# A change to a kernel

A Trainium2 kernel in Tile. Each change is traced through the code before it is run; then its result is given, and at the end why.

## The inputs

From the reference program:

~~~python
D_MODEL = 1024
BATCH = 1
SEQ = 256
DEPTH = 2
HEAD_DIM = 64
NSA_Q_HEADS = 6
NSA_KV_HEADS = 2
NSA_HPG = NSA_Q_HEADS // NSA_KV_HEADS
NSA_WIDTH = NSA_Q_HEADS * HEAD_DIM
N_BRANCH = 3
NSA_KV_COLS = N_BRANCH * 2 * NSA_KV_HEADS * HEAD_DIM
CMP_BLOCK = 32
CMP_STRIDE = 16
CMP_HIDDEN = 64
SEL_BLOCK = 64
SEL_TOP_N = 16
WINDOW = 512
FORCE_SCORE = 1.0e4
GLA_HEADS = 6
GLA_DK = 32
GLA_DV = 64
GLA_WIDTH = GLA_HEADS * GLA_DV
GLA_GATE_RANK = 16
GLA_GATE_NORM = 16.0
GLA_CHUNK = 64
POOL_WINDOWS = (2, 4, 8, 16)
POOL_GROUPS = 4
POOL_GROUP = 64
POOL_WIDTH = POOL_GROUPS * POOL_GROUP
MIX_WIDTH = NSA_WIDTH + GLA_WIDTH + POOL_WIDTH
SPLIT_SIZES = (NSA_WIDTH, NSA_KV_COLS, NSA_Q_HEADS * N_BRANCH,
               GLA_HEADS * GLA_DK, GLA_HEADS * GLA_DK, GLA_WIDTH, GLA_GATE_RANK, GLA_WIDTH,
               POOL_WIDTH)
P_IN = sum(SPLIT_SIZES)
D_FF = 4 * D_MODEL
ROPE_THETA = 500000.0
ROPE_DIM = HEAD_DIM // 4
Q_BLOCK = 128
SEL_Q_BLOCK = 32
LN_EPS = 1e-5
CONV_A = 4
def setup_inputs(seed=0):
    out = dict(first_inputs(seed))
    for name, value in second_inputs(seed + 1).items():
        if name != "x":
            out[name + "_2"] = value
    return out
def setup_inputs(seed=0):
    import zlib
    import numpy as np
    out = dict(_drawn_inputs(seed))
    spreads = {}
    factors = {'gla_b_gate': 8.0,
     'gla_norm_g': 8.0,
     'pool_scale': 8.0,
     'l0_lru_b_a_2': 39.829,
     'l0_lru_b_x_2': 8.0,
     'l0_ffn_conv_b_2': 5.399,
     'l1_ssm_conv_b_2': 7.753,
     'l1_ffn_conv_b_2': 8.0,
     'cmp_pos': 4.088}
    for name, (base, spread) in spreads.items():
        noise = np.random.default_rng([zlib.crc32(name.encode()), seed]).standard_normal(out[name].shape)
        drawn = base * np.exp(spread * noise) if base else spread * noise
        out[name] = __import__('jax').numpy.asarray(drawn.astype(out[name].dtype))
    for name, factor in factors.items():
        out[name] = (out[name] * factor).astype(out[name].dtype)
    return out
~~~

## The kernel

This version passes the check below. Parts that the changes do not touch are left out, as marked.

~~~python
from contextlib import ExitStack
import numpy as np
import concourse.bass as bass
import concourse.tile as tile
from concourse import mybir
F32 = mybir.dt.float32
F32R = mybir.dt.float32r
U32 = mybir.dt.uint32
AF = mybir.ActivationFunctionType
OP = mybir.AluOpType
AX = mybir.AxisListType
PSUM = bass.MemoryType.PSUM
L = 2
D = 1024
T1 = 256
NEG = -1.0e30
ALPHA = float(4.0 ** 0.25)
LN_EPS = 1e-5
WARM = 12
EPS = 1e-6
def _fm_chunks(w, per):
    k, m = w.shape
    n = m // (128 * per)
    a = w.reshape(k // 128, 128, n, per, 128)
    return np.ascontiguousarray(a.transpose(2, 1, 3, 0, 4)).reshape(n, 128, -1)
def _row_chunks(w, nk):
    k, m = w.shape
    a = w.reshape(k // (128 * nk), nk, 128, m)
    return np.ascontiguousarray(a.transpose(0, 2, 1, 3)).reshape(k // (128 * nk), 128, -1)
def _cols(v):
    return np.ascontiguousarray(np.asarray(v).reshape(-1, 128).T)
OFF = np.cumsum([0, 384, 768, 18, 192, 192, 384, 16, 384, 256])
# ... lines 33 to 46 left out
TM, FMC = _w_in_groups()
TMC = [len(g) for g in TM]
# ... lines 49 to 114 left out
def view(ap, off, dims):
    return bass.AP(tensor=ap.tensor, offset=ap.offset + off, ap=[list(ap.ap[0])] + [list(d) for d in dims])
def weights(a):
    def all_(name, piece=1024):
        for i in range(a[name].shape[0]):
            yield name, i, piece
# ... lines 121 to 149 left out
class Kern:
    def __init__(self, ctx, tc, a, vecs, nvec):
        self.ctx, self.tc, self.nc, self.a, self.vecs = ctx, tc, tc.nc, a, vecs
        E = ctx.enter_context
        self.const = E(tc.tile_pool(name="const", bufs=1))
        self.wraw = E(tc.tile_pool(name="wraw", bufs=3))
        self.whl = E(tc.tile_pool(name="whl", bufs=5))
        self.pp = E(tc.tile_pool(name="pp", bufs=1, space=PSUM))
        self.gi = 0
        self.nvec = nvec
        self.epst = {}
        self.order, self.raws = weights(a), []
    def tables(self, name, behind=None):
        with self.tc.issue_after(behind.ins) if behind else ExitStack():
            self.nc.scalar.preload_act_table_set(name)
    def eps(self, v):
        if v not in self.epst:
            t = self.const.tile([128, 1], F32, name=f"c{len(self.epst)}")
            self.nc.vector.memset(t, v)
            self.epst[v] = t
        return self.epst[v]
    def cload(self, name, pool=None, eng=None):
        ap = self.a[name]
        t = (pool or self.const).tile(list(ap.shape), F32, name=name)
        (eng or self.nc.sync).dma_start(t, ap)
        return t
    def v(self, name, k=0, p=128):
        o = self.vecs[name] + k
        return self.vec[0:p, o:o + 1]
    BANKS = {"mm": 2, "a": 2, "b": 1, "c": 1, "d": 2}
    GEMM = ("mm", "mm", "a", "a", "b", "c")
    def bank(self, tag="d"):
        return self.pp.tile([128, 512], F32, tag=tag, bufs=self.BANKS[tag], name=tag)
    def mbank(self):
        return self.bank("mm")
    def gbank(self):
        self.gi += 1
        return self.bank(self.GEMM[self.gi % len(self.GEMM)])
    def wchunk(self, ap, piece=1024):
        key, out = self.ready
        assert key == (ap.tensor.name, ap.offset, piece), (key, ap.tensor.name, ap.offset, piece)
        self.advance()
        return out
    def fetch(self):
        nxt = next(self.order, None)
        if nxt:
            name, i, piece = nxt
            ap = self.a[name][i]
            n = ap.shape[-1]
            raw = self.wraw.tile([128, 2048], F32, tag="raw", name="raw")
            self.dma = self.nc.sync.dma_start(raw[:, :n], ap)
            self.raws.append(((ap.tensor.name, ap.offset, piece), raw, n, piece))
    def advance(self):
# ... lines 203 to 207 left out
        for s in range(0, n, piece):
            h = self.whl.tile([128, 1024], F32R, tag="wh", name="wh")[:, :piece]
            l = self.whl.tile([128, 1024], F32R, tag="wl", name="wl")[:, :piece]
# ... lines 211 to 215 left out
    def warm(self, n, x, behind=None):
        with self.tc.issue_after(behind.ins) if behind else ExitStack():
            d = self.bank()
            for _ in range(n):
                self.nc.tensor.matmul(d[:, 0:128], lhsT=x, rhs=x, start=True, stop=True)
    def mm3(self, out, lh, ll, rh, rl, first, last, **kw):
        mm = self.nc.tensor.matmul
        mm(out, lhsT=lh, rhs=rh, start=first, stop=False, **kw)
        mm(out, lhsT=lh, rhs=rl, start=False, stop=False, **kw)
        self.pe = mm(out, lhsT=ll, rhs=rh, start=False, stop=last, **kw)
    def split(self, xh, xl, x):
        self.nc.scalar.activation(xh, x, AF.Copy)
        self.nc.vector.tensor_tensor(xl, x, xh, op=OP.subtract)
    def layernorm(self, pool, h, g, b, xh, xl, after=None, nd=7):
        nc = self.nc
        V, A = nc.vector, nc.scalar
        nt = lambda name: pool.tile([128, 272], F32, name=name, tag=name, bufs=1)[:, :256]
        z0 = nt("z0")
        csb = pool.tile([128, 272], F32R, name="c", tag="u", bufs=2)[:, :256]
        acc = pool.tile([128, 512], F32, name="acc2", tag="acc2", bufs=1)
        state = {}
        def first(k, y):
            if k == 0:
                V.scalar_tensor_tensor(z0, h[:, 0], ALPHA, y, op0=OP.mult, op1=OP.add)
                cp = self.bank()
                nc.tensor.matmul(cp[:, :256], lhsT=self.ones, rhs=z0, start=True, stop=True)
                A.activation(csb, cp[:, :256], AF.Copy, scale=1.0 / 128)
                V.tensor_tensor(h[:, 0], z0, csb, op=OP.subtract)
            else:
                V.scalar_tensor_tensor(h[:, k], h[:, k], ALPHA, y, op0=OP.mult, op1=OP.add)
        def shift(o):
            nc.tensor.matmul(o, lhsT=self.minus, rhs=csb, start=False, stop=True)
        def add(k, y):
            V.tensor_tensor(h[:, k], y, h[:, k], op=OP.add)
        def stats(k):
            sq = pool.tile([128, 272], F32, name="sq", tag="sq", bufs=3)[:, :256]
# ... lines 252 to 294 left out
    def first_block(self, h, after, late):
        with ExitStack() as c:
            E, tc = c.enter_context, self.tc
            self.c1 = E(tc.tile_pool(name="c1", bufs=1))
            xh, xl = (x[:, :, 0:256] for x in self.X)
            nc = self.nc
            z = self.c1.tile([128, 6, 128], F32, name="azero")
# ... lines 302 to 309 left out
            self.vec = self.c1.tile([128, self.nvec[0]], F32, name="vec1")
            nc.sync.dma_start(self.vec, self.a["vec1"])
            self.k1 = k
            def consts(*names):
                for n in names:
                    k[n] = self.cload(n, self.c1)
            self.minus = self.c1.tile([128, 128], F32R, name="minus")
            nc.scalar.activation(self.minus, self.ident, AF.Copy, scale=-1.0)
            self.consts = [lambda: consts("rope", "rst", "icnt"), lambda: consts("ones64", "nmask", "gmask"), late]
            self.S = self.c1.tile([64, 3, 3, 128], F32, name="S")
            nc.gpsimd.memset(self.S, 0.0)
            self.upad = self.c1.tile([128, 2, 272], F32, name="upad")
            nc.gpsimd.memset(self.upad, 0.0)
            for l in range(L):
                with ExitStack() as c2:
                    self.p1 = c2.enter_context(tc.tile_pool(name="p1", bufs=1))
                    self.w1 = c2.enter_context(tc.tile_pool(name="w1", bufs=2))
                    self.mix1(l, h, xh, xl)
                with ExitStack() as c2:
                    self.p1 = c2.enter_context(tc.tile_pool(name="p1f", bufs=1))
                    self.w1 = c2.enter_context(tc.tile_pool(name="w1f", bufs=2))
                    self.ffn1(l, h, xh, xl, after)
    def mix1(self, l, h, xh, xl):
# ... lines 333 to 335 left out
        V, A = nc.vector, nc.scalar
        sm = p1.tile([128, 64 + 64 + 256 + 192], F32, name="sml", tag="sml", bufs=1)
        (nc.scalar if l else nc.sync).dma_start(sm, a[f"sm{l}"])
        cw1 = p1.tile([128, 2, 16, 64], F32, name="cw1", tag="cw1", bufs=1)
# ... lines 340 to 342 left out
        def stage(i):
            if l == 0:
                with self.tc.issue_after(self.dma.ins):
                    self.consts[i]()
                    if i == 1:
                        cw(nc.sync)
        w2, pos, pw, wg2 = sm[:, 0:64], sm[:, 64:128], sm[:, 128:384], sm[0:16, 384:576]
        def tok(n, evac):
            C = TMC[n]
# ... lines 352 to 368 left out
        def fm(n, evac):
            (wh, wl), = self.wchunk(a[f"winf{l}"][n])
            ps = self.mbank()[:, :256]
            for k in range(8):
                s = slice(k * 128, k * 128 + 128)
                self.mm3(ps, wh[:, s], wl[:, s], xh[:, k], xl[:, k], k == 0, k == 7)
            evac(ps)
        def rope(x):
            tab = k1["rope"]
            ra = w1.tile([128, 2, 6, 16], F32, name="ra", tag="ra", bufs=1)
            rb = w1.tile([128, 2, 6, 16], F32, name="rb", tag="rb", bufs=1)
            cosb = view(tab, 0, [[32, 2], [0, 6], [1, 16]])
            sa = view(tab, 16, [[32, 2], [0, 6], [1, 8]])
            sb = view(tab, 24, [[32, 2], [0, 6], [1, 8]])
            V.tensor_tensor(ra, x[:, :, :, 0:16], cosb, op=OP.mult)
            V.tensor_tensor(rb[:, :, :, 0:8], x[:, :, :, 8:16], sa, op=OP.mult)
            V.tensor_tensor(rb[:, :, :, 8:16], x[:, :, :, 0:8], sb, op=OP.mult)
            V.tensor_tensor(x[:, :, :, 0:16], ra, rb, op=OP.add)
        def to_T(dst, src):
            for j in range(3):
                b = self.bank()
                for t in range(2):
                    tr(b[:, t * 128:t * 128 + 128], src[:, t, 2 * j:2 * j + 2].rearrange("p a b -> p (a b)"))
                A.activation(dst[:, j], b[:, :256], AF.Copy)
        mh = p1.tile([128, 8, 256], F32R, name="mh", tag="mh")
        ml = p1.tile([128, 8, 256], F32R, name="ml", tag="ml")
        qsb = p1.tile([128, 2, 6, 64], F32, name="qsb", tag="tb")
        gsb = p1.tile([128, 2, 34], F32, name="gsb", tag="gsb")
        qT = p1.tile([128, 3, 256], F32, name="qT", tag="qT")
        def ev_q(t, ps):
            A.activation(qsb[:, t].rearrange("p a b -> p (a b)"), ps[:, :384], AF.Copy)
            V.tensor_copy(gsb[:, t], ps[:, 384:418])
        tok(1, ev_q)
        stage(0)
        glT = p1.tile([16, 256], F32, name="glT", tag="glT")
# ... lines 404 to 407 left out
        gq = p1.tile([64, 3, 256], F32, name="gq", tag="gq")
        gk = p1.tile([64, 3, 256], F32, name="gk", tag="gk")
        for p in range(3):
            def ev(ps, p=p):
                A.activation(gq[:, p], ps[0:64], AF.Copy)
                A.activation(gk[:, p], ps[64:128], AF.Copy)
            fm(1 + p, ev)
        stage(1)
        G = self.gla_front(l, gq, gk, glT, wg2)
        rope(qsb)
        to_T(qT, qsb)
        sg = p1.tile([128, 2, 18], F32, name="sg", tag="sg")
# ... lines 420 to 422 left out
        pl = p1.tile([128, 2, 256], F32, name="pl", tag="pl")
        ic = k1["icnt"].rearrange("p (a b) -> p a b", a=2)
        for p in range(2):
            u = up[:, p]
            fm(7 + p, lambda ps, u=u: A.activation(u[:, 16:], ps, AF.Copy))
            s2, s4, s8 = (w1.tile([128, 512], F32, name="P", tag="P", bufs=3) for _ in range(3))
# ... lines 429 to 442 left out
            t = w1.tile([128, 256], F32, name="pm", tag="og")
# ... lines 444 to 446 left out
        ksb = p1.tile([128, 2, 6, 64], F32, name="ksb", tag="gos")
        tok(0, lambda t, ps: A.activation(ksb[:, t].rearrange("p a b -> p (a b)"), ps[:, :384], AF.Copy))
        rope(ksb)
        kT = p1.tile([128, 3, 256], F32, name="kT", tag="kT")
        to_T(kT, ksb)
        vcT = p1.tile([128, 256], F32, name="vcT", tag="vcT")
        fm(0, lambda ps: A.activation(vcT, ps, AF.Copy))
        tb = [p1.tile([128, 16, 2, 15], F32, name=f"tb{j}", tag=f"tb{j}") for j in range(2)]
# ... lines 455 to 466 left out
        hx = w1.tile([128, 30], F32, name="hx", tag="hx")
        hu = w1.tile([128, 30], F32, name="hu", tag="hu")
# ... lines 469 to 482 left out
        kc = p1.tile([128, 15], F32, name="kc", tag="kc")
        vc = p1.tile([15, 128], F32, name="vc", tag="vc")
        A.activation(kc, cb[:, 0:15], AF.Copy)
        A.activation(vc, vb[0:15, 0:128], AF.Copy)
        vsb = p1.tile([128, 2, 256], F32, name="vsb", tag="vsb")
        tok(2, lambda t, ps: A.activation(vsb[:, t], ps[:, :256], AF.Copy))
        gv = p1.tile([128, 2, 384], F32, name="gv", tag="tb")
        tok(3, lambda t, ps: A.activation(gv[:, t], ps[:, :384], AF.Copy))
        gos = p1.tile([128, 3, 256], F32, name="gos", tag="gos")
        self.gla_back(l, G, gv, gos)
        self.nsa(l, qT, kT, kc, vsb, vc, sg, mh, ml)
        big = p1.tile([128, 2048], F32, name="big", tag="cw1")
        gs = big[:, 0:768].rearrange("p (a t) -> p a t", a=3)
        for p in range(3):
            og = w1.tile([128, 256], F32, name="og", tag="og")
# ... lines 498 to 504 left out
        def last(m, o):
            add(m, o)
            stats(m)
# ... lines 508 to 524 left out
    def ffn1(self, l, h, xh, xl, after):
        nc, a, p1, w1 = self.nc, self.a, self.p1, self.w1
        V, A = nc.vector, nc.scalar
        hh = p1.tile([128, 32, 256], F32R, name="hh", tag="hh")
        hl = p1.tile([128, 32, 256], F32R, name="hl", tag="hl")
        def relu2(m, o):
            r = w1.tile([128, 256], F32, name="r", tag="r")
            v = w1.tile([128, 256], F32, name="v", tag="v")
            A.activation(r, o, AF.Relu)
            V.tensor_tensor(v, r, r, op=OP.mult)
            self.split(hh[:, m], hl[:, m], v)
# ... lines 536 to 562 left out
    def sigm_from_neg(self, out, nx):
        A = self.nc.scalar
        A.activation(out, nx, AF.Exp)
        A.activation(out, out, AF.Ln, bias=1.0)
        A.activation(out, out, AF.Exp, scale=-1.0)
    def nsa(self, l, qT, kT, kc, vsb, vc, sg, mh, ml):
# ... lines 569 to 572 left out
        for t in range(2):
            W = 128 * (t + 1)
            q = slice(t * 128, t * 128 + 128)
            P = w1.tile([128, 6, 15], F32, name="pc", tag="pc")
# ... lines 577 to 583 left out
            m = w1.tile([128, 6], F32, name="cm", tag="cm")
# ... lines 585 to 594 left out
            for g in range(2):
# ... lines 596 to 598 left out
                cT = w1.tile([15, 384], F32, name="cT", tag="cT", bufs=1)
# ... lines 600 to 602 left out
            for h in range(3):
                for g in range(2):
# ... lines 605 to 607 left out
                    P = w1.tile([128, 512], F32, name="P", tag="P", bufs=3)
                    m = w1.tile([128, 2], F32, name="m2", tag="m2", bufs=4)
                    sm = w1.tile([128, 2], F32, name="s2", tag="s2", bufs=4)
# ... lines 611 to 625 left out
                    PT = w1.tile([128, 512], F32, name="PT", tag="PT", bufs=2)
# ... lines 627 to 634 left out
    def gla_front(self, l, gq, gk, glT, wg2):
        nc, p1, w1, k1 = self.nc, self.p1, self.w1, self.k1
        mm, V, A = nc.tensor.matmul, nc.vector, nc.scalar
        x = p1.tile([64, 3, 256], F32, name="gx", tag="ta")
        y = p1.tile([64, 3, 256], F32, name="gy", tag="gy")
        e = p1.tile([64, 3, 256], F32, name="ge", tag="ge")
        kt = p1.tile([128, 2, 192], F32, name="gkt", tag="gkt")
        dc = p1.tile([64, 3, 4], F32, name="dc", tag="dc")
# ... lines 643 to 669 left out
    def gla_back(self, l, G, gv, gos):
# ... lines 671 to 673 left out
        S = self.S
# ... lines 675 to 689 left out
        for t in range(2):
# ... lines 691 to 712 left out
            sq = w1.tile([128, 3, 128], F32, name="gsq", tag="gsq", bufs=1)
# ... lines 714 to 722 left out
NF = 22
SLOPES = [float(2.0 ** (-8.0 * (i + 1) / 16)) for i in range(16)]
def prep2(i, add, vec):
# ... lines 726 to 772 left out
    vec("dtb", np.tile(g("l1_dt_bias"), 4)[:, None])
    vec("alog", np.tile(g("l1_a_log"), 4)[:, None])
# ... lines 775 to 799 left out
class Kern2(Kern):
    def run(self, out):
        nc, a, tc = self.nc, self.a, self.tc
        E = self.ctx.enter_context
        st = E(tc.tile_pool(name="st", bufs=1))
        self.nrm = E(tc.tile_pool(name="nrm", bufs=1))
        h = st.tile([128, 8, T2], F32, name="h")
        self.X = [st.tile([128, 8, T2], F32R, name=n) for n in ("xh", "xl")]
# ... lines 808 to 816 left out
        v2 = st.tile([128, self.nvec[1]], F32, name="vec2")
        def late():
            nc.sync.dma_start(h[:, :, 0:16], a["metaT"].rearrange("p (k t) -> p k t", k=8))
            nc.sync.dma_start(v2, a["vec2"])
        w = self.vecs["mix_pre_norm0"]
        after, done = self.prenorm(h, lambda k: v2[:, w + k:w + k + 1], 0)
        self.first_block(x, after, late)
        self.vec = v2
        self.yn = E(tc.tile_pool(name="p2", bufs=1)).tile([128, 8, T2], F32, name="yn")
        wv = lambda name: lambda k: self.v(name, k)
        for l in range(2):
# ... lines 828 to 830 left out
            with ExitStack() as c2:
                self.p1 = c2.enter_context(tc.tile_pool(name=f"mx{l}", bufs=1))
                self.w1 = c2.enter_context(tc.tile_pool(name=f"mw{l}", bufs=2))
# ... lines 834 to 839 left out
            with ExitStack() as c2:
                self.p1 = c2.enter_context(tc.tile_pool(name=f"ff{l}", bufs=1))
                self.w1 = c2.enter_context(tc.tile_pool(name=f"fw{l}", bufs=2))
# ... lines 843 to 848 left out
    def rms_rstd(self, sqs, n, N, warm=False):
        nc = self.nc
        st = self.bank()[:, :N]
        for i, s in enumerate(sqs):
            last = nc.tensor.matmul(st, lhsT=self.ones, rhs=s, start=i == 0, stop=i == len(sqs) - 1)
        if warm:
            self.warm(WARM, self.ones, last)
        rs = self.nrm.tile([128, T2], F32, name="rs", tag="rs", bufs=1)[:, :N]
        nc.scalar.activation(rs, st, AF.Ln, scale=1.0 / n, bias=self.eps(EPS))
        self.last = nc.scalar.activation(rs, rs, AF.Exp, scale=-0.5)
        return rs
    def sumsq(self, state, k, x, N):
        nc = self.nc
        sq = self.nrm.tile([128, T2], F32, name="sq", tag="sq", bufs=3)[:, :N]
        nc.scalar.activation(sq, x, AF.Square)
        if k == 0:
            state["a"] = sq
        elif k < 7:
            acc = state["a"] if k > 1 else self.nrm.tile([128, T2], F32, name="acc", tag="acc", bufs=1)[:, :N]
            nc.vector.tensor_tensor(acc, state["a"], sq, op=OP.add)
            state["a"] = acc
        else:
            state["s"] = [state["a"], sq]
    def prenorm(self, h, w, lo):
        nc = self.nc
        N = T2 - lo
        state = {}
        def after(k):
            x = h[:, k, lo:]
            nc.scalar.activation(self.X[0][:, k, lo:], x, AF.Copy, scale=w(k))
            nc.vector.scalar_tensor_tensor(self.X[1][:, k, lo:], x, w(k), self.X[0][:, k, lo:], op0=OP.mult, op1=OP.subtract)
            self.sumsq(state, k, x, N)
        return after, lambda: self.rms_rstd(state["s"], D, N)
    def normalized(self, h, w, rs, lo, z, ks=range(8)):
        N = T2 - lo
        for k in ks:
            u = self.nrm.tile([128, T2], F32, name="u", tag="u", bufs=2)[:, :N]
            self.nc.vector.scalar_tensor_tensor(u, h[:, k, lo:], self.v(w, k), rs, op0=OP.mult, op1=OP.mult)
            self.split(z[0][:, k, lo:], z[1][:, k, lo:], u)
    def scaled(self, o, rs):
        N = o.shape[-1]
        t = self.w1.tile([128, T2], F32, name="so", tag="so", bufs=2)[:, :N]
        self.nc.vector.tensor_tensor(t, o, rs, op=OP.mult)
        return t
    def postnorm(self, h, w, lo):
        nc = self.nc
        N = T2 - lo
        y = self.yn
        state = {}
        def feed(k, ps, first=True, last=True):
            if first:
                if last:
                    self.sumsq(state, k, ps, N)
                nc.scalar.activation(y[:, k, :N], ps, AF.Copy, scale=self.v(w, k) if last else 1.0)
            else:
                state["w"] = True
                nc.vector.tensor_tensor(y[:, k, :N], ps, y[:, k, :N], op=OP.add)
                self.sumsq(state, k, y[:, k, :N], N)
        def finish(after):
            rs = self.rms_rstd(state["s"], D, N, True)
            for k in range(8):
                if "w" in state:
                    nc.vector.scalar_tensor_tensor(y[:, k, :N], y[:, k, :N], self.v(w, k), rs, op0=OP.mult, op1=OP.mult)
                else:
                    nc.vector.tensor_tensor(y[:, k, :N], y[:, k, :N], rs, op=OP.mult)
                nc.vector.tensor_tensor(h[:, k, lo:], h[:, k, lo:], y[:, k, :N], op=OP.add)
                after(k)
        return feed, finish
    def gemm_k(self, chunks, M, x, banks):
        nk = 8 // chunks.shape[0]
        for k in range(8):
            if k % nk == 0:
                pcs = self.wchunk(chunks[k // nk], 1024 if M == 512 else M)
            per = pcs[0][0].shape[-1] // M
            wh, wl = pcs[(k % nk) // per]
            for m, ps in enumerate(banks):
                s = slice((k % per) * M + m * 128, (k % per) * M + m * 128 + 128)
                self.mm3(ps, wh[:, s], wl[:, s], x[0][:, k], x[1][:, k], k == 0, k == 7)
    def ffn2(self, l, h, rs, lo, lo2, feed):
        nc, a, p1, w1 = self.nc, self.a, self.p1, self.w1
        V, A = nc.vector, nc.scalar
        N, N2 = T2 - lo, T2 - lo2
        sh = N - N2
        X = [x[:, :, lo:] for x in self.X]
        z = [p1.tile([128, 8, T2], F32R, name=f"fz{i}") for i in range(2)]
        Z = [x[:, :, lo:] for x in z]
        self.tables("gelu_apprx_tanh_and_others", self.last)
        hh = p1.tile([128, NF, T2], F32R, name="hh2", tag="hh2")
        hl = p1.tile([128, NF, T2], F32R, name="hl2", tag="hl2")
        def conv(o, t):
            y = w1.tile([128, T2], F32, name="cv", tag="cv", bufs=4)[:, :N2]
            A.activation(y, o[:, sh:], AF.Identity, scale=self.v(f"fcw2{l}", t), bias=self.v(f"fcb{l}", t))
            for j in (1, 2):
                z = max(0, j - sh)
                if j == 1:
                    y1 = w1.tile([128, T2], F32, name="cv1", tag="cv1", bufs=2)[:, :N]
# ... lines 945 to 950 left out
        def gated(j, og, ou):
            g = conv(og, j)
            u = conv(ou, NF + j)
            self.last = A.activation(g, g, AF.Gelu_apprx_tanh)
            V.tensor_tensor(u, g, u, op=OP.mult)
            self.split(hh[:, j, :N2], hl[:, j, :N2], u)
# ... lines 957 to 960 left out
        NU = 13
# ... lines 962 to 975 left out
        for m in range(8):
            o = self.gbank()[:, :N2]
            A_ = [(p, list(range(i * 8, i * 8 + 8))) for i, p in enumerate(self.wchunk(a[f"fdna{l}"][m]))] if m % 2 == 0 else []
            if m % 2 == 0:
                bp = self.wchunk(a[f"fdnb{l}"][m // 2], 768)
            B_ = [(bp[m % 2], list(range(16, 22)))]
            if m % 2:
                A_ = [(p, list(range(i * 8, i * 8 + 8))) for i, p in enumerate(self.wchunk(a[f"fdna{l}"][m]))]
# ... lines 984 to 991 left out
    def gemm8(self, chunks, xh, xl, N, sink, bank=None):
        m = 0
        for c in range(chunks.shape[0]):
            for wh, wl in self.wchunk(chunks[c]):
                o = (bank or self.mbank)()[:, :N]
                for k in range(8):
                    s = slice(k * 128, k * 128 + 128)
                    self.mm3(o, wh[:, s], wl[:, s], xh[:, k], xl[:, k], k == 0, k == 7)
                sink(m, o)
                m += 1
    def conv4(self, y, o, pre, t):
        self.nc.scalar.activation(y, o, AF.Identity, scale=self.v(f"{pre}cw3", t), bias=self.v(f"{pre}cb", t))
        for j in (1, 2, 3):
            self.nc.vector.scalar_tensor_tensor(y[:, j:], o[:, :T2 - j], self.v(f"{pre}cw{3 - j}", t), y[:, j:],
                                                op0=OP.mult, op1=OP.add)
    def softplus(self, x, tmp):
        nc = self.nc
        V, A = nc.vector, nc.scalar
        e, w, ln = (tmp[:, i] for i in range(3))
        A.activation(e, x, AF.Abs)
        A.activation(e, e, AF.Exp, scale=-1.0)
        V.tensor_scalar(w, e, 1.0, None, op0=OP.add)
        last = A.activation(ln, w, AF.Ln)
        V.scalar_tensor_tensor(w, w, -1.0, e, op0=OP.add, op1=OP.subtract)
        V.tensor_tensor(ln, ln, w, op=OP.subtract)
        V.scalar_tensor_tensor(x, x, 0.0, ln, op0=OP.max, op1=OP.add)
        return last
    def griffin(self, h, rs, feed):
        nc, a, p1, w1 = self.nc, self.a, self.p1, self.w1
        V, A, mm = nc.vector, nc.scalar, nc.tensor.matmul
        X = self.X
        Z = [p1.tile([128, 8, T2], F32R, name=f"az{i}") for i in range(2)]
# ... lines 1024 to 1026 left out
        gt = p1.tile([128, 8, T2], F32, name="lgt")
        xc = p1.tile([128, 8, T2], F32, name="lxc", tag="lxc")
        tr = p1.tile([128, 8, T2], F32, name="ltr", tag="ltr")
        tt = p1.tile([128, 8, T2], F32, name="ltt")
# ... lines 1031 to 1038 left out
        sp = p1.tile([128, 8], F32, name="lsp")
        o = self.vecs["lam"]
        V.tensor_scalar(sp, self.vec[:, o:o + 8], -1.0, None, op0=OP.mult)
        last = self.softplus(sp, p1.tile([128, 4, 8], F32, name="lst"))
        V.tensor_scalar(sp, sp, -4.0, None, op0=OP.mult)
        hb_ = p1.tile([128, 16], F32, name="lhb")
        o = self.vecs["lba"]
        V.tensor_scalar(hb_, self.vec[:, o:o + 16], 0.5, None, op0=OP.mult)
        ns = p1.tile([128, 18], F32, name="lns")
# ... lines 1048 to 1053 left out
        def lru_gates(k):
            ti = w1.tile([128, T2], F32, name="lti", tag="ll1", bufs=3)
            for j, dst in ((0, tr[:, k]), (1, ti)):
                g = self.bank()[:, :T2]
                w = lw[:, (k * 2 + j) * 128:(k * 2 + j) * 128 + 128]
                mm(g, lhsT=w, rhs=xc[:, k], start=True, stop=True)
                A.activation(dst, g, AF.Tanh, scale=0.5, bias=hb_[:, j * 8 + k:j * 8 + k + 1])
            V.scalar_tensor_tensor(xc[:, k], ti, 1.0, xc[:, k], op0=OP.add, op1=OP.mult)
            return A.activation(tt[:, k], tr[:, k], AF.Tanh, scale=sp[:, k:k + 1], bias=sp[:, k:k + 1])
        def lru(k):
            l1 = w1.tile([128, T2], F32, name="ll1", tag="ll1", bufs=3)
            A.activation(l1, tt[:, k], AF.Ln, scale=-1.0, bias=1.0)
            A.activation(tt[:, k], tt[:, k], AF.Ln, scale=-0.5, bias=self.eps(1e-37))
            V.tensor_tensor(l1, tt[:, k], l1, op=OP.subtract)
            A.activation(l1, l1, AF.Exp, scale=0.5)
            V.tensor_tensor(l1, l1, xc[:, k], op=OP.mult)
            A.activation(tr[:, k], tr[:, k], AF.Exp, scale=sp[:, k:k + 1], bias=sp[:, k:k + 1])
            V.tensor_tensor_scan(l1, tr[:, k], l1, 0.0, op0=OP.mult, op1=OP.add)
            V.tensor_tensor(l1, l1, gt[:, k], op=OP.mult)
            self.split(X[0][:, k], X[1][:, k], l1)
        def ev_x(m, o):
            self.conv4(xc[:, m], o, "l", m)
            self.last = lru_gates(m)
        self.gemm8(a["ain"][2:6], *Z, T2, ev_x, self.gbank)
        kT = p1.tile([128, T2], F32, name="akT")
        vT = p1.tile([128, T2], F32, name="avT")
        qT = p1.tile([128, 8, T2], F32, name="aqT")
        vA = p1.tile([128, 2, 128], F32, name="avA")
        vM = p1.tile([16, 128], F32, name="avM")
        def ev_qkv(m, o):
            if m == 0:
                A.activation(kT[:, 0:128], o[:, 144:272], AF.Copy)
                A.activation(kT[:, 128:256], o[:, 16:144], AF.Copy)
                A.activation(kT[:, 256:272], o[:, 0:16], AF.Copy)
            elif m == 1:
                A.activation(vT, o, AF.Copy)
                b = self.bank()
                for j in range(2):
                    nc.tensor.transpose(b[:, j * 128:j * 128 + 128], vT[:, 16 + 128 * j:144 + 128 * j], self.ident)
                nc.tensor.transpose(b[0:16, 256:384], vT[:, 0:16], self.ident)
                A.activation(vA.rearrange("p a b -> p (a b)"), b[:, 0:256], AF.Copy)
                A.activation(vM, b[0:16, 256:384], AF.Copy)
            else:
                A.activation(qT[:, m - 2], o, AF.Copy, scale=slope[:, 18 + m - 2:19 + m - 2])
        for c in range(5):
            self.gemm8(a["ain"][6 + c:7 + c], *Z, T2, lambda m, o: ev_qkv(2 * c + m, o), self.gbank if c < 3 else None)
            with self.tc.issue_after(self.last.ins):
                if c == 1:
                    self.tables("natural_log_exp_and_others")
                for k in range(2 * c - 2, 2 * c) if c else ():
                    lru(k)
        yb = [p1.tile([128, 8, T2], F32R, name=f"yb{i}", tag=t) for i, t in enumerate(("lxc", "ltr"))]
        qM = p1.tile([128, 8, 16], F32, name="aqM")
        V.tensor_copy(qM, qT[:, :, 0:16])
        def softmax(P, m, hs, nsk, scales):
            n = P.shape[1]
            V.tensor_tensor(m[:, 0, :n], m[:, 0, :n], hs, op=OP.mult)
            V.tensor_tensor(m[:, 0, :n], m[:, 0, :n], nsk, op=OP.min)
            V.tensor_tensor(m[:, 1, :n], m[:, 0, :n], nsk, op=OP.subtract)
            A.activation(m[:, 1, :n], m[:, 1, :n], AF.Exp)
            for i in range(n):
                A.activation(P[:, i], P[:, i], AF.Exp, scale=scales[i], bias=m[:, 0, i:i + 1],
                             accum_out=m[:, 2, i:i + 1])
            V.tensor_tensor(m[:, 2, :n], m[:, 2, :n], m[:, 1, :n], op=OP.add)
            V.reciprocal(m[:, 2, :n], m[:, 2, :n])
        def scores(P, sc, b, m):
            V.tensor_tensor_reduce(P, sc, b, scale=-0.125, scalar=3.0e38, op0=OP.add, op1=OP.min, accum_out=m)
        def attend(blk, kv, hb):
            W = 272 if blk else 144
            k0 = 0 if blk else 128
            q0 = 16 + 128 * blk
            bt = bias[:, 144:416] if blk else bias[:, 0:144]
            kp = slice(kv * 64, kv * 64 + 64)
            P = w1.tile([128, 4, T2], F32, name="aP", tag="aP")[:, :, :W]
            m = w1.tile([128, 3, 4], F32, name="am", tag="am")
            h0 = kv * 8 + hb * 4
            for i in range(4):
                sc = self.bank("a")
                mm(sc[:, :W], lhsT=qT[kp, hb * 4 + i, q0:q0 + 128], rhs=kT[kp, k0:272], start=True, stop=True)
                scores(P[:, i], sc[:, :W], bt, m[:, 0, i:i + 1])
            softmax(P, m, slope[:, h0:h0 + 4], ns[:, h0:h0 + 4], [-s for s in SLOPES[h0:h0 + 4]])
            nb = 2 if blk else 1
            for i in range(4):
                V.tensor_scalar(P[:, i], P[:, i], m[:, 2, i:i + 1], None, op0=OP.mult)
            PT = w1.tile([128, 4, 2, 128], F32, name="aPT", tag="aPT", bufs=1)
            PM = w1.tile([16, 512], F32, name="aPM", tag="aPM")
            pm = self.bank()
            for i in range(4):
                nc.tensor.transpose(pm[0:16, i * 128:i * 128 + 128], P[:, i, 128 * nb:128 * nb + 16], self.ident)
            A.activation(PM, pm[0:16], AF.Copy)
            per = 2 if blk else 4
            for i0 in range(0, 4, per):
                pt = self.bank("b")
                for i in range(per):
                    for j in range(nb):
                        c = (i * nb + j) * 128
                        nc.tensor.transpose(pt[:, c:c + 128], P[:, i0 + i, j * 128:j * 128 + 128], self.ident)
                A.activation(PT[:, i0:i0 + per, 0:nb],
                             pt.rearrange("p (a b c) -> p a b c", a=per, b=nb), AF.Copy)
            o = self.bank("c")
            mm(o[kp], lhsT=vM[:, kp], rhs=PM, start=True, stop=False, skip_group_check=True)
            for i in range(4):
                for j in range(nb):
                    vv = vA[:, (1 - j) if blk else 0, kp]
                    mm(o[kp, i * 128:i * 128 + 128], lhsT=vv, rhs=PT[:, i, j], start=False, stop=j == nb - 1,
                       skip_group_check=True)
            ov = o[kp].rearrange("p (a t) -> p a t", a=4)
            s = slice(hb * 4, hb * 4 + 4)
            self.split(yb[0][kp, s, q0:q0 + 128], yb[1][kp, s, q0:q0 + 128], ov)
        def attend_meta(kv):
            kp = slice(kv * 64, kv * 64 + 64)
            sc = self.bank("a")
            mm(sc[:, 0:16], lhsT=qM[kp].rearrange("p a b -> p (a b)"), rhs=kT[kp, 256:272], start=True, stop=True)
            P = w1.tile([128, 1, 16], F32, name="aPq", tag="aPq")
            m = w1.tile([128, 3, 4], F32, name="am", tag="am")
            scores(P[:, 0], sc[:, 0:16], bias[:, 416:432], m[:, 0, 0:1])
            softmax(P, m, slope[:, 16 + kv:17 + kv], ns[:, 16 + kv:17 + kv], [slope[:, 26 + kv:27 + kv]])
            V.tensor_scalar(P[:, 0], P[:, 0], m[:, 2, 0:1], None, op0=OP.mult)
            pt = self.bank("b")
            nc.tensor.transpose(pt[0:16, 0:128], P[:, 0], self.ident)
            PM = w1.tile([16, 512], F32, name="aPM", tag="aPM")
            A.activation(PM[:, 0:128], pt[0:16, 0:128], AF.Copy)
            o = self.bank("c")
            mm(o[kp, 0:128], lhsT=vM[:, kp], rhs=PM[:, 0:128], start=True, stop=True)
            ov = o[kp, 0:128].rearrange("p (a t) -> p a t", a=8)
            self.split(yb[0][kp, :, 0:16], yb[1][kp, :, 0:16], ov)
        with self.tc.issue_after(self.last.ins):
            for hb in range(2):
                for blk in (1, 0):
                    for kv in range(2):
                        attend(blk, kv, hb)
            for kv in range(2):
                attend_meta(kv)
        self.gemm8(a["aouta"], *X, T2, lambda m, o: feed(m, o, True, False))
        self.gemm8(a["aoutb"], *yb, T2, lambda m, o: feed(m, o, False, True))
    def mamba(self, h, rs, feed):
        nc, a, p1, w1 = self.nc, self.a, self.p1, self.w1
        V, A, mm, tr = nc.vector, nc.scalar, nc.tensor.matmul, nc.tensor.transpose
        X = self.X
        Z = [p1.tile([128, 8, T2], F32R, name=f"sz{i}") for i in range(2)]
        lo = 14
        cut = lambda z: [x[:, :, lo:] for x in z]
        dram = self.ctx.enter_context(self.tc.tile_pool(name="scr", bufs=1, space=bass.MemoryType.DRAM))
        tri = self.cload("stri", p1)
        rst = self.cload("srst", p1)
        mh = [X, Z]
        g0 = [self.bank(t)[:, :T2] for t in ("b", "a", "a", "c", "mm")]
        self.gemm_k(a["bina"], 640, X, g0)
        na = p1.tile([128, 1], F32, name="sna")
        A.activation(na, self.v("alog"), AF.Exp)
        V.tensor_scalar(na, na, -1.0, None, op0=OP.mult)
        dt = p1.tile([128, T2], F32, name="sdt")
        V.tensor_tensor(dt, g0[0], rs, op=OP.mult)
        A.activation(dt, dt, AF.Identity, bias=self.v("dtb"))
        self.last = self.softplus(dt, w1.tile([128, 4, T2], F32, name="sst_", tag="scsb"))
        da = p1.tile([128, T2], F32, name="sda")
        cs = p1.tile([128, T2], F32, name="scs")
        V.tensor_scalar(da, dt, na, None, op0=OP.mult)
        V.tensor_tensor_scan(cs, rst, da, 0.0, op0=OP.mult, op1=OP.add)
        csd = dram.tile([32, T2], F32, name="csd")
        nc.sync.dma_start(csd, cs[0:32])
        lc = p1.tile([32, 2], F32, name="slc")
        V.tensor_copy(lc, view(cs[0:32], 15, [[128, 2]]))
        lcd = dram.tile([32, 2], F32, name="lcd")
        nc.sync.dma_start(lcd, lc)
        V.tensor_copy(cs[32:64], dt[32:64])
        cT = p1.tile([128, 2, 64], F32, name="scT")
        c0 = p1.tile([16, 64], F32, name="sc0")
        b = self.bank("b")
        for c in range(2):
            tr(b[:, c * 64:c * 64 + 64], cs[0:64, 16 + 128 * c:144 + 128 * c], self.ident[0:64, 0:64])
        tr(b[0:16, 128:192], cs[0:64, 0:16], self.ident[0:64, 0:64])
        A.activation(cT.rearrange("p a b -> p (a b)"), b[:, 0:128], AF.Copy)
        A.activation(c0, b[0:16, 128:192], AF.Copy)
        bc = lambda h, n, p, inner: bass.AP(tensor=csd.tensor, offset=csd.offset + h * T2, ap=[[0, p]] + inner)
        last = p1.tile([128, 32, 2], F32, name="slast")
        nc.sync.dma_start(last.rearrange("p a b -> p (a b)"), bass.AP(tensor=lcd.tensor, offset=lcd.offset, ap=[[0, 128], [1, 64]]))
        w0 = p1.tile([16, 32], F32, name="sw0")
        wc = p1.tile([128, 32], F32, name="swc")
        dec = p1.tile([128, 32], F32, name="sdec")
        V.tensor_tensor(w0, last[0:16, :, 0], c0[:, 0:32], op=OP.subtract)
        V.tensor_tensor(wc, last[:, :, 1], cT[:, 0, 0:32], op=OP.subtract)
        def conv_silu(dst, o, t):
            y = w1.tile([128, T2], F32, name="scv", tag="scv", bufs=3)
            self.conv4(y, o, "s", t)
            silu(dst, y)
        def silu(dst, x):
            with self.tc.issue_after(self.last.ins):
                self.silus.append(A.activation(dst, x, AF.Silu))
        ssqs = [p1.tile([128, 4, T2], F32, name=f"sssq{i}") for i in range(2)]
        yall = [self.yn, p1.tile([128, 8, T2], F32, name="syb")]
        def mdbank():
            self.gi += 1
            return self.bank("mm" if self.gi % 2 else "d")
        def ends():
            A.activation(w0, w0, AF.Exp)
            A.activation(wc, wc, AF.Exp)
            A.activation(dec, last[:, :, 1], AF.Exp)
            V.tensor_tensor(w0, w0, c0[:, 32:64], op=OP.mult)
            V.tensor_tensor(wc, wc, cT[:, 0, 32:64], op=OP.mult)
        def decays(g):
            csb = w1.tile([128, 4, T2], F32, name="scsb", tag="scsb")
            nc.sync.dma_start(csb, bc(4 * g, 4, 128, [[1, 4 * T2]]))
            e2 = w1.tile([128, 2, T2], F32, name="se2", tag="se2")
            for e in range(2):
                nc.sync.dma_start(e2[e * 64:e * 64 + 64], bc(4 * g + e, 2, 64, [[2 * T2, 2], [1, T2]]))
            with self.tc.issue_after(self.last.ins if g == 1 else self.silus[-1].ins):
                if g != 1:
                    self.tables("natural_log_exp_and_others")
                if g == 5:
                    rstd(0)
                if g == 0:
                    ends()
                A.activation(e2, e2, AF.Exp)
                W = w1.tile([128, 2, 4, 128], F32, name="sW", tag="sW")
                W0 = w1.tile([16, 4, 16], F32, name="sW0", tag="sW0")
                for c in range(2):
                    for i in range(4):
                        A.activation(W[:, c, i], csb[:, i, 16 + 128 * c:144 + 128 * c], AF.Relu, scale=-1.0,
                                     bias=cT[:, c, 4 * g + i:4 * g + i + 1])
                V.tensor_tensor(W0, csb[0:16, :, 0:16], view(c0, 4 * g, [[1, 4], [0, 16]]), op=OP.subtract)
                V.tensor_scalar(W0, W0, 0.0, None, op0=OP.min)
                A.activation(W, W, AF.Exp, scale=-1.0)
                self.last = A.activation(W0, W0, AF.Exp)
            if g:
                self.tables("silu_and_others", self.last)
            self.decay.append((W, W0, e2))
        NORM = range(4, 12)
        def group(g):
            u = X if g < 2 else Z
            yb = yall[g // 4][:, (g % 4) * 2:(g % 4) * 2 + 2]
            B = w1.tile([128, T2], F32, name="sB", tag="sB")
            C = w1.tile([128, T2], F32, name="sC", tag="sC")
            x = w1.tile([128, 2, T2], F32, name="sx", tag="sx")
            zz = w1.tile([128, 2, T2], F32, name="szz", tag="szz")
            def sink(m, o):
                if g < 2:
                    o = self.scaled(o, rs[:, T2 - o.shape[-1]:])
                if m == 0:
                    conv_silu(B, o, 16 + g)
                elif m == 1:
                    conv_silu(C, o, 24 + g)
                elif m < 4:
                    conv_silu(x[:, m - 2], o, 2 * g + m - 2)
                else:
                    silu(zz[:, m - 4, lo:], o)
                if g * 6 + m in NORM:
                    self.normalized(h, "mix_pre_norm1", rs, 0, Z, (NORM.index(g * 6 + m),))
                step(6 * g + m)
            if g > 1:
                decays(g)
            if g:
                self.gemm8(a["bin"][3 * g - 2:3 * g], *u, T2, sink, mdbank)
                self.gemm8(a["bin"][3 * g:3 * g + 1], *cut(u), T2 - lo, lambda m, o: sink(4 + m, o), mdbank)
            else:
                for m in range(4):
                    sink(m, g0[m + 1])
                self.gemm8(a["bin"][0:1], *cut(u), T2 - lo, lambda m, o: sink(4 + m, o), mdbank)
                decays(0)
                decays(1)
            stages = ssd(g, B, C, x, zz, yb, *self.decay.pop(0))
            for n in STEPS:
                slots.setdefault(6 * g + 6 + n, []).append(stages)
        STEPS = (0, 1, 3, 4, 5)
        slots = {}
        def step(n):
            with self.tc.issue_after(self.pe.ins):
                for stages in slots.get(n, ()):
                    next(stages, None)
        def ssd(g, B, C, x, zz, yb, W, W0, e2):
            cb = self.bank("b")
            for c in range(2):
                s = slice(16 + 128 * c, 144 + 128 * c)
                mm(cb[:, c * 128:c * 128 + 128], lhsT=B[:, s], rhs=C[:, s], start=True, stop=True)
            mm(cb[0:16, 256:272], lhsT=B[:, 0:16], rhs=C[:, 0:16], start=True, stop=True)
            cm = w1.tile([128, 272], F32, name="scm", tag="scm", bufs=1)
            V.tensor_tensor(cm[:, 0:256].rearrange("p (c l) -> p c l", c=2), cb[:, 0:256].rearrange("p (c l) -> p c l", c=2),
                            view(tri, 0, [[0, 2], [1, 128]]), op=OP.mult)
            V.tensor_tensor(cm[0:16, 256:272], cb[0:16, 256:272], tri[0:16, 0:16], op=OP.mult)
            V.tensor_tensor(W, W, view(cm, 0, [[128, 2], [0, 4], [1, 128]]), op=OP.mult)
            V.tensor_tensor(W0, W0, view(cm[0:16], 256, [[0, 4], [1, 16]]), op=OP.mult)
            yield
            xt = self.bank("a")
            for c in range(2):
                for j in range(2):
                    tr(xt[:, c * 256 + j * 128:c * 256 + j * 128 + 128], x[:, j, 16 + 128 * c:144 + 128 * c], self.ident)
            xd = w1.tile([128, 2, 4, 64], F32, name="sxd", tag="sxd")
            xw = w1.tile([128, 4, 64], F32, name="sxw", tag="sxw")
            x4 = xt.rearrange("p (c h d) -> p c h d", c=2, h=4)
            V.tensor_tensor(xd, x4, view(cT, 32 + 4 * g, [[64, 2], [1, 4], [0, 64]]), op=OP.mult)
            V.tensor_tensor(xw, x4[:, 0], view(wc, 4 * g, [[1, 4], [0, 64]]), op=OP.mult)
            xt0 = self.bank("a")
            for j in range(2):
                tr(xt0[0:16, j * 128:j * 128 + 128], x[:, j, 0:16], self.ident)
            tr(xt0[0:16, 256:384], B[:, 0:16], self.ident)
            tr(xt0[:, 384:512], B[:, 16:144], self.ident)
            xd0 = w1.tile([16, 4, 64], F32, name="sxd0", tag="sxd0", bufs=1)
            xw0 = w1.tile([16, 4, 64], F32, name="sxw0", tag="sxw0", bufs=1)
            x04 = xt0[0:16, 0:256].rearrange("p (h d) -> p h d", h=4)
            V.tensor_tensor(xd0, x04, view(c0, 32 + 4 * g, [[1, 4], [0, 64]]), op=OP.mult)
            V.tensor_tensor(xw0, x04, view(w0, 4 * g, [[1, 4], [0, 64]]), op=OP.mult)
            bt = w1.tile([128, 256], F32, name="sbt", tag="sbt", bufs=1)
            A.activation(bt[0:16, 0:128], xt0[0:16, 256:384], AF.Copy)
            A.activation(bt[:, 128:256], xt0[:, 384:512], AF.Copy)
            yield
            st = self.bank("c")
            pv = w1.tile([128, 2, 4, 64], F32, name="spv", tag="spv")
            mm(st[:, 0:256], lhsT=bt[0:16, 0:128], rhs=xw0.rearrange("p h d -> p (h d)"), start=True, stop=True)
            mm(st[:, 256:512], lhsT=bt[:, 128:256], rhs=xw.rearrange("p h d -> p (h d)"), start=True, stop=True)
            s4 = st.rearrange("p (c h d) -> p c h d", c=2, h=4)
            A.activation(pv[:, 0], s4[:, 0], AF.Copy)
            V.tensor_tensor(pv[:, 1], pv[:, 0], view(dec, 4 * g, [[1, 4], [0, 64]]), op=OP.mult)
            V.tensor_tensor(pv[:, 1], pv[:, 1], s4[:, 1], op=OP.add)
            yield
            yo = self.bank("a")
            for q in range(2):
                for c in range(2):
                    mm(yo[:, q * 256 + c * 128:q * 256 + c * 128 + 128],
                       lhsT=pv[:, c, 2 * q:2 * q + 2].rearrange("p h d -> p (h d)"),
                       rhs=C[:, 16 + 128 * c:144 + 128 * c], start=True, stop=True)
            yd = self.bank("a")
            for q in range(2):
                for c in range(2):
                    for e in range(2):
                        mm(yd[e * 64:e * 64 + 64, q * 256 + c * 128:q * 256 + c * 128 + 128],
                           lhsT=xd[:, c, 2 * q + e], rhs=W[:, c, 2 * q + e], start=True, stop=True)
            y0 = self.bank("c")
            for q in range(2):
                for e in range(2):
                    mm(y0[e * 64:e * 64 + 64, q * 16:q * 16 + 16], lhsT=xd0[:, 2 * q + e], rhs=W0[:, 2 * q + e],
                       start=True, stop=True)
            A.activation(yb[:, :, 0:16], y0[:, 0:32].rearrange("p (q l) -> p q l", q=2), AF.Copy)
            v2 = lambda t: t.rearrange("p (q l) -> p q l", q=2)
            V.tensor_tensor(yb[:, :, 16:], v2(yo), e2[:, :, 16:], op=OP.mult)
            V.tensor_tensor(yb[:, :, 16:], yb[:, :, 16:], v2(yd), op=OP.add)
            for j in range(2):
                V.scalar_tensor_tensor(yb[:, j, lo:], x[:, j, lo:], self.v("dsk", 2 * g + j), yb[:, j, lo:],
                                       op0=OP.mult, op1=OP.add)
            V.tensor_tensor(yb[:, :, lo:], yb[:, :, lo:], zz[:, :, lo:], op=OP.mult)
            sq = [self.nrm.tile([128, T2], F32, name="sq", tag="sq", bufs=3) for _ in range(2)]
            for j in range(2):
                A.activation(sq[j][:, lo:], yb[:, j, lo:], AF.Square)
            yield
            ss = self.bank("b")[:, lo:T2]
            for j in range(2):
                mm(ss, lhsT=self.ones, rhs=sq[j][:, lo:], start=j == 0, stop=j == 1)
            A.activation(ssqs[g // 4][:, g % 4, lo:], ss, AF.Copy)
        def rstd(half):
            ssq = ssqs[half][:, :, lo:]
            A.activation(ssq, ssq, AF.Ln, scale=1.0 / 256, bias=self.eps(EPS))
            A.activation(ssq, ssq, AF.Exp, scale=-0.5)
        def normed(half, k):
            y = yall[half][:, k, lo:]
            V.scalar_tensor_tensor(y, y, self.v("gnorm", half * 8 + k), ssqs[half][:, k // 2, lo:], op0=OP.mult, op1=OP.mult)
            self.split(*(x[:, k, lo:] for x in mh[half]), y)
        def outa(m, o):
            feed(m, o, True, False)
            step(48 + m)
            if m == STEPS[-1]:
                self.tables("natural_log_exp_and_others", self.silus[-1])
                rstd(1)
                for k in range(8):
                    normed(1, k)
        self.silus, self.decay = [], []
        self.tables("silu_and_others", self.last)
        for g in range(8):
            group(g)
            if g > 4:
                for k in ((0, 1), (2, 3, 4), (5, 6, 7))[g - 5]:
                    normed(0, k)
        self.gemm8(a["bouta"], *cut(mh[0]), T2 - lo, outa)
        self.gemm8(a["boutb"], *cut(mh[1]), T2 - lo, lambda m, o: feed(m, o, False, True))
def _pack(i):
    arrays, vecs, nvec = {}, {}, []
    def add(name, v):
        arrays[name] = np.ascontiguousarray(v, dtype=np.float32)
    for prep, consts, name in ((prep1, consts1, "vec1"), (prep2, consts2, "vec2")):
        parts, n = [], [0]
        def vec(name, v):
            vecs[name] = n[0]
            parts.append(np.asarray(v))
            n[0] += v.shape[1]
        prep(i, add, vec)
        consts(add)
        add(name, np.concatenate(parts, 1))
        nvec.append(n[0])
    return arrays, vecs, nvec
def body(ctx, tc, a, vecs, nvec, out):
    nc = tc.nc
    Kern2(ctx, tc, a, vecs, nvec).run(out)
def kernel(**inputs):
    import concourse.bacc as bacc
    from concourse.bass_utils import run_bass_kernel_spmd
    inputs = {k: np.asarray(v) for k, v in inputs.items()}
    arrays, vecs, nvec = _pack(inputs)
    nc = bacc.Bacc("TRN2", target_bir_lowering=False, num_devices=1)
    a = {k: nc.dram_tensor(k, v.shape, F32, kind="ExternalInput").ap() for k, v in arrays.items()}
    out = nc.dram_tensor("out", (8, 128, T1), F32, kind="ExternalOutput").ap()
    with tile.TileContext(nc) as tc, ExitStack() as ctx:
        body(ctx, tc, a, vecs, nvec, out)
    r = run_bass_kernel_spmd(nc, [arrays], core_ids=[0])
    o = r.results[0]["out"]
    return np.ascontiguousarray(o.transpose(2, 0, 1)).reshape(1, T1, D)
~~~

## The check

Each version is built for the chip and then run in the instruction-level simulator with its race detector on. The run must end, and the outputs must be finite and agree with the reference within bounds. A version can fail by a data race, a semaphore race, a deadlock, NaN or inf, wrong values, a read of memory that it has not written, or a refusal by the build. The simulator fills memory that was never written with NaN and refuses most reads of bytes that still belong to an earlier tile. Tile gives a tile its slot at its first write; tiles of one tag take their slots in the order in which the code first writes them, while other ready work may be reordered; a deadlock over slots is found when the kernel is built. The race detector takes semaphore waits and drains, with what follows from them, as order. Queue order serves between TensorE's matmuls and transposes, except in the row-tile case below; on another engine it does not order a compute instruction's write after an earlier compute instruction's read, whatever the distance. It also counts as data races, when nothing orders them, two engines on one PSUM bank and 32-partition quadrant, reads included; two matmuls from different row tiles of one tiling mode into one bank and quadrant; and two Pool instructions in which different Q7 cores both read or both write the same 16 partitions, the cores being counted from each operand's start partition. A wait on an engine's compute instruction covers its earlier compute instructions. Most reads of SBUF or PSUM bytes last written under another tensor's name are refused, padding included.

## Change 1, to the kernel above

~~~diff
--- before.py
+++ after.py
@@ -1314,7 +1314,7 @@
             stages = ssd(g, B, C, x, zz, yb, *self.decay.pop(0))
             for n in STEPS:
                 slots.setdefault(6 * g + 6 + n, []).append(stages)
-        STEPS = (0, 1, 3, 4, 5)
+        STEPS = (0, 1, 3, 4, 7)
         slots = {}
         def step(n):
             with self.tc.issue_after(self.pe.ins):
~~~

### Trace

1. The single hunk changes the last entry of `STEPS` from 5 to 7. It moves the fifth stage of each `ssd` generator, and through `if m == STEPS[-1]` in `outa` it moves the tail that runs `rstd(1)` and `normed(1, k)`. The things touched are the `slots` indices, the `ss` bank (tag "b", one buffer), the `sq` tiles (tag "sq", three buffers) and the `ssqs` tiles. No shape changes.

2. Slot arithmetic. `slots.setdefault(6 * g + 6 + n, [])` now files group g at 6g+6, 6g+7, 6g+9, 6g+10 and 6g+13. `step(6 * g + m)` runs with m from 0 to 5, so group g owns steps 6g to 6g+5. The first four stages still run during group g+1. The fifth stage used to run at 6g+11, the last step of group g+1; it now runs at 6g+13, which is m=1 of group g+2.
   - g=0: steps 6, 7, 9, 10, 13.
   - g=3: steps 24, 25, 27, 28, 31.
   - g=7: steps 48, 49, 51, 52, 55.

3. Does any generator miss its last stage? Group 6 ends at step 49 and group 7 at 55. `outa` calls `step(48 + m)`, and `feed` fills eight column blocks of `y`, so m reaches 7 and step 55 runs. The test `m == STEPS[-1]` is met at m=7, after `step(55)`. `rstd(1)` therefore follows all writes of `ssqs[1]` (groups 4 to 7 at steps 37, 43, 49 and 55). The tail is sound.

4. Can two stages at one step clash? Step 6g+13 holds group g's fifth stage and group g+1's second. Group g was appended earlier, so its `next` comes first. That stage takes bank "b" for `ss`; the previous holder is group g+1's `cb` from step 6g+12, whose matmuls and `V.tensor_tensor` readers all sit before that stage's `yield`. Group g+2's `cb` comes at 6g+18, after `A.activation(ssqs[g // 4][:, g % 4, lo:], ss, AF.Copy)` has been written. Bank "b" closes without a cycle.

5. Do the `sq` tiles last long enough? They are written at 6g+10 and read at 6g+13; the next pair is allocated at 6g+16. `outa` feeds with `last=False`, and in the printed `feed` that branch calls no `sumsq`. Thus the three buffers suffice, and group 7's pair is read at step 55 before the later feeds.

6. Who reads `ssqs[0]`, and when? `rstd(0)` is called inside `decays`: `if g == 5: rstd(0)`. In `group`, `if g > 1: decays(g)` stands before the `gemm8` calls, so `decays(5)` is written after step 29 and before step 30.

7. Which columns of `ssqs[0]` have been written by then? Group 0's fifth stage is at step 13, group 1's at 19, group 2's at 25 and group 3's at 31. Step 31 lies inside group 5's `gemm8`, after `rstd(0)`. With the old value it was step 29, the last step of group 4, just ahead of the call. So `ssqs[0][:, 3, lo:]` has no writer at the time of the call.

8. Could Tile reorder the write ahead of the read? Dependences follow the order in which the code issues accesses. The `Ln` in `rstd(0)` reads and writes `ssqs[half][:, :, lo:]`, all four columns; the later Copy into column 3 becomes a write that must follow it. The `issue_after` on `self.silus[-1].ins` only delays the `Ln`; it does not bring group 3's Copy forward. The misordering is therefore fixed on every schedule.

9. What are the bytes? `ssqs` tiles come from `p1.tile([128, 4, T2], F32, name=f"sssq{i}")` in a pool with one buffer. They get no memset in the printed code, and only the stage Copy writes them before `rstd`. Column 3 thus holds either the NaN fill or what an earlier pool's tile left at that address. The Ln reads these bytes before anything under the name `sssq0` has written them there.

10. Later consequence: step 31 overwrites column 3 with raw sums of squares, with no Ln or Exp afterwards. `normed(0, 6)` and `normed(0, 7)`, run after group 7, use `ssqs[0][:, 3, lo:]` as the scale. Were the read tolerated, the result would be finite but wrong in two of sixteen blocks.

11. Weighing: the tail, bank and `sq` suspicions close. The read in step 9 is certain and comes well before the wrong scale of step 10. Forecast: the run stops at `rstd(0)` on a read of `ssqs[0]` column 3 that this tile never wrote; a NaN or wrong-values report is the less likely form.

Verdict before the run: it reads memory that it has not written, or goes out of bounds (chance of passing: 2 in 100).

### Result

The version read memory that it had not written, or went out of bounds.

~~~text
RuntimeError: Attempt to read data for sbuf tensor sssq0_12807 (id: 1513) accessed memory that's potentially conflicting with
  - hh2_10060 (line 936, 
~~~

## Trying a fix

Steps 7 and 9 found this fault: `sssq0` in the message is `ssqs[0]`, and the conflicting `hh2`, named with line 936 before the text is cut, is `ffn2`'s earlier tile. `rstd(0)` must follow step 31, and the `normed(0, k)` calls must follow it.

~~~diff
--- before.py
+++ after.py
@@ -1261,5 +1261,5 @@
                 if g != 1:
                     self.tables("natural_log_exp_and_others")
-                if g == 5:
+                if g == 6:
                     rstd(0)
                 if g == 0:
@@ -1419,6 +1419,6 @@
         for g in range(8):
             group(g)
-            if g > 4:
-                for k in ((0, 1), (2, 3, 4), (5, 6, 7))[g - 5]:
+            if g > 5:
+                for k in ((0, 1, 2, 3), (4, 5, 6, 7))[g - 6]:
                     normed(0, k)
         self.gemm8(a["bouta"], *cut(mh[0]), T2 - lo, outa)
~~~

`decays(6)` is written after step 35, so all four columns of `ssqs[0]` are filled before `Ln`. All eight `normed(0, k)` calls now follow groups 6 and 7, after `rstd(0)` and before `bouta` reads `X` or `feed` overwrites `self.yn`. No tile or bank is added. The remaining risk is a slot or scheduling conflict from the later DVE work; the unchanged order of tables and buffers makes that unlikely. Chance of passing: 91 in 100.

The patched version passed the check.

The run confirms the cure in the simulator; the patched version was not run on a chip. The new order is needed: the `Ln` now follows group 3's Copy, and `STEPS` keeps its 7. It gives up the first `normed(0, k)` blocks being issued ahead of group 6. The loop after `group(5)` is another place for `rstd(0)`, with its own table load. That place was not tried, and neither hunk was tested alone.

## Why change 1 failed

The rule is that most reads of SBUF or PSUM bytes last written under another tensor's name are refused; the check states it. Tile orders accesses as the code issues them, so no wait could put a later-written Copy ahead of `Ln`. Before the change, step 29 closed group 4 just ahead of `decays(5)`, and that protected the read.

A chip would be harmed (not run): the later Copy leaves a raw sum of squares in column 3, and `normed(0, 6)` and `normed(0, 7)` scale by it. The code settles this.

The trace in hindsight. The forecast was right. Step 7 decided it, with the call placed by step 6.

The result settles the doubt left in step 9 between the NaN fill and an earlier pool's bytes: an earlier tile's bytes lay there. Step 10's second fault, a raw scale in two blocks, was not run; the patched version lacks it, since group 3's sums land at step 31 and `rstd(0)` comes in `decays(6)`, after step 35.

The failing run stopped before the tail and so did not test step 3. The patched version keeps the 7, runs through step 55 and passes, which bears out steps 3 to 5 in closing their suspicions.

To carry over. When a change delays a stage filed in a slot table, compute the new slot for every group. For each consumer, called from the table or outside it, compare its place in the code with the slot of the last producer of what it reads.
